# A change to a kernel

A Trainium2 kernel in raw Bass. Each change is traced through the code before it is run; then its result is given, and at the end why.

## The inputs

From the reference program:

~~~python
D_MODEL = 1024
BATCH = 1
SEQ = 512
DEPTH = 2
DEC_BATCH = 8
DEC_SEQ = 16
PAST_LEN = 256
CHUNK = 64
N_A = DEPTH // 2
N_B = DEPTH - N_A
HEAD_A = 64
H_A = D_MODEL // HEAD_A
LORA_DECAY = 64
LORA_AAA = 64
LORA_GATE = 128
HEAD_B = 64
H_B = D_MODEL // HEAD_B
D_B = H_B * HEAD_B
D_FF = -(-8 * D_MODEL // (3 * 256)) * 256
QBLK = 128
RMS_EPS = 1e-5
GN_EPS = 64e-5
SCALE = HEAD_B ** -0.5
F32 = jnp.float32
kernel_name = 'rwkv7_fox_yoco_stream_step'
_drawn_inputs = setup_inputs
def setup_inputs(seed: int = 0) -> dict:
    key = jax.random.key(seed)
    ks = iter(jax.random.split(key, 48))
    nrm = lambda shape, scale: scale * jax.random.normal(next(ks), shape, jnp.float32)
    uni = lambda shape, lo, hi: jax.random.uniform(next(ks), shape, jnp.float32, lo, hi)
    D = D_MODEL
    return {
        'x_prompt': nrm((BATCH, SEQ, D), 1.0),
        'x_sample': nrm((DEC_BATCH, DEC_SEQ, D), 1.0),
        'state_shift': nrm((N_A, DEC_BATCH, D), 1.0),
        'state_wkv': nrm((N_A, DEC_BATCH, H_A, HEAD_A, HEAD_A), 0.5),
        'cache_k': nrm((DEC_BATCH, PAST_LEN, H_B, HEAD_B), 1.0),
        'cache_v': nrm((DEC_BATCH, PAST_LEN, H_B, HEAD_B), 1.0),
        'cache_logf': jax.nn.log_sigmoid(uni((DEC_BATCH, PAST_LEN, H_B), 1.0, 4.0)),
        'ln1_g': 1.0 + nrm((DEPTH, D), 0.02),
        'ln2_g': 1.0 + nrm((DEPTH, D), 0.02),
        'w_gate': nrm((DEPTH, D, D_FF), D ** -0.5),
        'w_up': nrm((DEPTH, D, D_FF), D ** -0.5),
        'w_down': nrm((DEPTH, D_FF, D), D_FF ** -0.5),
        'mu': uni((N_A, 6, D), 0.0, 1.0),
        'w_r': nrm((N_A, D, D), D ** -0.5),
        'w_k': nrm((N_A, D, D), D ** -0.5),
        'w_v': nrm((N_A, D, D), D ** -0.5),
        'w_o': nrm((N_A, D, D), D ** -0.5),
        'w0': uni((N_A, D), -5.0, 1.0),
        'w1': nrm((N_A, D, LORA_DECAY), D ** -0.5),
        'w2': nrm((N_A, LORA_DECAY, D), 0.1 * LORA_DECAY ** -0.5),
        'a0': nrm((N_A, D), 0.5),
        'a1': nrm((N_A, D, LORA_AAA), D ** -0.5),
        'a2': nrm((N_A, LORA_AAA, D), 0.1 * LORA_AAA ** -0.5),
        'g1': nrm((N_A, D, LORA_GATE), D ** -0.5),
        'g2': nrm((N_A, LORA_GATE, D), LORA_GATE ** -0.5),
        'k_k': 0.85 + nrm((N_A, D), 0.02),
        'k_a': 1.0 + nrm((N_A, D), 0.02),
        'r_k': nrm((N_A, H_A, HEAD_A), 0.1),
        'lnx_g': 1.0 + nrm((N_A, D), 0.02),
        'lnx_b': nrm((N_A, D), 0.02),
        'kv_g': 1.0 + nrm((D,), 0.02),
        'w_kvf': nrm((D, 2 * D_B + H_B), D ** -0.5),
        'b_f': uni((H_B,), 1.0, 4.0),
        'w_q': nrm((N_B, D, D_B), D ** -0.5),
        'w_ob': nrm((N_B, D_B, D), D_B ** -0.5),
        'final_g': 1.0 + nrm((D,), 0.02),
    }
def setup_inputs(seed=0):
    import zlib
    import numpy as np
    out = dict(_drawn_inputs(seed))
    spreads = {}
    factors = {'ln2_g': 2.987,
     'w1': 8.0,
     'w2': 8.0,
     'k_k': 8.794,
     'k_a': 2.703,
     'lnx_g': 4.817,
     'lnx_b': 4.442,
     'kv_g': 2.771,
     'final_g': 8.655,
     'cache_k': 3.299,
     'cache_v': 2.954,
     'cache_logf': 8.0}
    for name, (base, spread) in spreads.items():
        noise = np.random.default_rng([zlib.crc32(name.encode()), seed]).standard_normal(out[name].shape)
        drawn = base * np.exp(spread * noise) if base else spread * noise
        out[name] = __import__('jax').numpy.asarray(drawn.astype(out[name].dtype))
    for name, factor in factors.items():
        out[name] = (out[name] * factor).astype(out[name].dtype)
    return out
~~~

## The kernel

This version passes the check below. Parts that the changes do not touch are left out, as marked.

~~~python
import numpy as np
D = 1024
P = 128
NF = D // P
TP = 512
NS = 8
TS = 16
T = TP + NS * TS
HALF = T // 2
NT = T // P
NPT = TP // P
HD = 64
NH = D // HD
PAST = 256
FFT = (12, 10)
CW = 256
EXT = TP + 1 + NS * (TS + 1)
LEVELS = (2, 4, 8, 16, 32, 64)
SAMPLE_LEVELS = 3
TABLE = {}
# ... lines 21 to 28 stand in the diff
VECTORS = ("ln1_0", "ln1_1", "ln2_0", "ln2_1", "mu0", "mu1", "mu2", "mu3", "mu4", "mu5", "w0", "a0", "k_k", "k_a",
           "r_k", "kv_g", "final_g", "lnx_g", "lnx_b")
NV = len(VECTORS)
def tables():
    t = np.zeros((P, TABLE_W), np.float32)
    def put(name, a):
        lo, hi = TABLE[name]
        t[:, lo:hi] = a
    row, col = np.arange(P)[:, None], np.arange(P)[None, :]
# ... lines 38 to 44 left out
    put("pair", (row % 2 == 0) & (col == row + 1))
    lv = np.zeros((P, len(LEVELS), P // 2))
    for n, m in enumerate(LEVELS):
        first = np.array([c for c in range(P) if c % (2 * m) < m])[None, :]
        lv[:, n] = (row // (2 * m) == first // (2 * m)) & (row % (2 * m) >= m)
    put("level", lv.reshape(P, -1))
    keep = np.ones(T)
# ... lines 52 to 69 stand in the diff
    return m.reshape(P, NS * P)
def chunk_stream():
    full = NF * CW
    s = []
    for w in ("w_r", "w_lora", "w_k", "w_v", "w_o"):
        s += [(w, n, full) for n in range(1 if w == "w_lora" else D // CW)]
    def ffn(layer):
        out, at = [], 0
# ... lines 78 to 87 left out
def build(nc, src, dst):
    from concourse import mybir
    F32, F32R = mybir.dt.float32, mybir.dt.float32r
    ALU, ACT, AX = mybir.AluOpType, mybir.ActivationFunctionType, mybir.AxisListType
    MUL, ADD, SUB, MAX = ALU.mult, ALU.add, ALU.subtract, ALU.max
    GAMMA = float(np.exp(-0.5))
    start = 16512
    class Space:
        def __init__(self, at, end):
            self.at, self.end = at, end
        def __call__(self, name, shape, dt=F32, rows=P):
            size = 4 * int(np.prod(shape))
            assert self.at + size <= self.end, (name, self.at + size - self.end)
            t = nc.alloc_sbuf_tensor_at(name, [rows, *shape], dt, offset=self.at)
            self.at += (size + 31) // 32 * 32
            return t
# ... lines 104 to 119 left out
    v_tok = fixed("v_tok", [NT, D])
# ... lines 121 to 125 left out
    work_at = fixed.at
    rings_at = 229344 - 4 * 6 * NF * CW
# ... lines 128 to 138 left out
    split_f = work("split_f", [2, T])
# ... lines 140 to 178 left out
    slot_size = 4 * NF * CW
    def in_ring(part):
        return Space(rings_at + part, 229344)
    ring0 = in_ring(0)
    s_ar = ring0("s_ar", [2, 2, NS * TS])
    s_from = ring0("s_from", [2, 2, NS * TS], rows=HD)
    inv_n = ring0("inv_n", [2, NT, P])
    inv_t = in_ring(2 * slot_size - 4 * 2 * NT * P)("inv_t", [2, 2, NT, P])
    bk_tok = in_ring(4 * slot_size - 4 * 2 * NT * P)("bk_tok", [2, NT, 2, P])
    off = in_ring(4 * slot_size + 4 * 2 * NT * P)("off", [2, 2, NT, P])
    key_t = Space(rkv_at, rkv_end)("key_t", [NF, T])
    query_t = Space(rkv_at + 4 * NF * T, rkv_end)("query_t", [NF, T])
# ... lines 191 to 221 stand in the diff
        return table[0:rows, lo:hi]
    def col(name, k):
        n = VECTORS.index(name)
        return vec[:, n, k:k + 1]
    ident = tab("ident")
    def pair_of(bank, rows=P, n=HALF):
        return ps[0:rows, bank:bank + 2, 0:n]
# ... lines 229 to 231 left out
    def S(name):
        if name not in semaphores:
            semaphores[name] = nc.alloc_semaphore(name)
        return semaphores[name]
    bank_filled = [nc.alloc_semaphore(f"bank{b}_filled") for b in range(8)]
    bank_read = [nc.alloc_semaphore(f"bank{b}_read") for b in range(8)]
    uses, owner, place = [0] * 8, [None] * 8, {}
    def take(key, bank, width=1):
        waits = sorted({owner[b] for b in range(bank, bank + width) if owner[b] is not None})
        place[key] = (bank, uses[bank], waits)
        uses[bank] += 1
        for b in range(bank, bank + width):
            owner[b] = (bank, uses[bank])
    def claim(pe, key):
        for bank, n in place[key][2]:
            pe.wait_ge(bank_read[bank], n)
        return place[key][0]
    def fill(mm, key):
        mm.then_inc(bank_filled[place[key][0]], 1)
    def filled(eng, key):
        bank, n, _ = place[key]
        eng.wait_ge(bank_filled[bank], n + 1)
        return bank
    def read(ins, key):
        ins.then_inc(bank_read[place[key][0]], 1)
    def emptied(eng, key):
        bank, n, _ = place[key]
        eng.wait_ge(bank_read[bank], n + 1)
    def emptied_at(*key):
        bank, n, _ = place[key]
        return bank_read[bank], n + 1
    def filled_at(*key):
        bank, n, _ = place[key]
        return bank_filled[bank], n + 1
    stream = chunk_stream()
    first_of = {}
    for n, (w, i, _) in enumerate(stream):
        first_of.setdefault(w, n)
    C_R, C_L, C_K, C_V, C_O = (first_of[w] for w in ("w_r", "w_lora", "w_k", "w_v", "w_o"))
    C_KV, C_F, C_Q, C_OB = (first_of[w] for w in ("w_kv", "w_f", "w_q", "w_ob"))
# ... lines 272 to 313 left out
    for k, step, hh in ((4, "s_from", 0), (6, "s_pre", 0), (7, "s_u", 0), (9, "s_out", 0),
                        (10, "s_state", 0), (13, "s_state", 1)):
# ... lines 316 to 325 left out
        for hh in range(2):
# ... lines 327 to 353 left out
    for c in range(C_O + 1, C_O + 4):
        for q in range(4):
            take(("lin", c, q), (c + 1) % 2 * 4 + q)
    ffn_plan(0)
    take(("rms", 2), 6, 2)
    for c in range(C_KV, C_KV + 4):
        lin_plan(c)
    for c in range(C_KV + 4, C_KV + 8):
        lin_plan(c, 3)
# ... lines 363 to 382 stand in the diff
    take(("rms", 4), 6, 2)
    USERS = ["r", "w", "a", "g", "k", "v", "o", "ffn0", "kv", "q", "ob", "ffn1"]
    use = {n: i for i, n in enumerate(USERS)}
    def x_of(user):
        return (y_hi, y_lo) if user in ("w", "g") else (x_hi, x_lo)
    class Chain:
        def __init__(self, eng, name):
            self.eng, self.sem, self.n = eng, S(name), 0
        def mark(self, ins):
            ins.then_inc(self.sem, 1)
# ... lines 393 to 398 left out
    def load_chunk(sp, c):
        w, i, n = stream[c]
        if c >= 2:
            sp.wait_ge(S("w_lo_made"), c - 1)
        sp.dma_start(raw[:, c % 2, 0:n], src[w][i]).then_inc(S(f"raw{c % 2}_in"), 16)
# ... lines 404 to 424 left out
    def make_hi(act, c):
        n = stream[c][2]
        act.wait_ge(S(f"raw{c % 2}_in"), 16 * (c // 2 + 1))
        if c >= 2:
            wait_chunk_used(act, c - 2)
        act.activation(w_hi[:, c % 2, 0:n], raw[:, c % 2, 0:n], ACT.Copy).then_inc(S("w_hi_made"), 1)
    def make_lo(dve, c):
        n = stream[c][2]
        dve.wait_ge(S("w_hi_made"), c + 1)
        dve.tensor_tensor(w_lo[:, c % 2, 0:n], raw[:, c % 2, 0:n], w_hi[:, c % 2, 0:n].bitcast(F32), SUB) \
           .then_inc(S("w_lo_made"), 1)
# ... lines 436 to 446 left out
    LAST_CHUNKS = {"r": C_L - 1, "k": C_V - 1}
# ... lines 448 to 462 left out
    def pe_by_tiles(pe, c, user, k0, k1):
        last = LAST_CHUNKS.get(user) == c
# ... lines 465 to 508 left out
    def pe_pair(pe, key, c, width, user, m0=0):
# ... lines 510 to 512 left out
        bank = claim(pe, key)
# ... lines 514 to 522 left out
    def act_x_hi(act, user, k, source, source_made):
        act.wait_ge(*source_made)
        before = [u for u in USERS[:use[user]] if x_of(u)[0] is x_of(user)[0]]
        if before and before[-1] in RELEASED and k < NF - 1:
            act.wait_ge(S("tile_released"), (NF - 1) * RELEASED.index(before[-1]) + k + 1)
        elif before:
            act.wait_ge(*user_end[before[-1]])
        act.activation(x_of(user)[0][:, k, :], source, ACT.Copy).then_inc(S("x_hi_made"), 1)
    def dve_x_lo(dve, user, k, source):
        xh, xl = x_of(user)
        dve.wait_ge(S("x_hi_made"), 8 * use[user] + k + 1)
        dve.tensor_tensor(xl[:, k, :], source, xh[:, k, :].bitcast(F32), SUB).then_inc(S("x_lo_made"), 1)
# ... lines 535 to 554 left out
        bank = claim(pe, ("rms", j))
# ... lines 556 to 564 left out
        bank = filled(dve, ("rms", j))
# ... lines 566 to 676 left out
        bank = filled(dve, key)
# ... lines 678 to 733 left out
        key = ("low", m)
        bank = filled(act, key)
# ... lines 736 to 742 left out
    def pool_first(pool, chain):
# ... lines 744 to 746 left out
        for k in range(NF):
            pool.wait_ge(S("normed"), k + 1)
            for prompt in (True, False):
                x = xn[:, k, :]
                ins = pool.tensor_tensor(plain(diff[:, k, :], prompt), tokens(x, prompt, 0), tokens(x, prompt, 1), SUB)
# ... lines 752 to 756 left out
    def dve_first(dve, chain):
        dve_rms(dve, 0, chain, rms_inv0, rms_tmp0, squares0[:, 0, :])
        dve.wait_ge(S("vectors_in"), 16)
        for k in range(NF):
            for prompt in (True, False):
                ins = dve.scalar_tensor_tensor(tokens(xn[:, k, :], prompt, 1), plain(h[:, k, :], prompt),
                                               col("ln1_0", k), plain(rms_inv0[:, :], prompt), MUL, MUL)
            ins.then_inc(S("normed"), 1)
# ... lines 765 to 779 left out
        dve.reciprocal(low_g[:, :], low_g[:, :]).then_inc(S("low_g_made"), 1)
# ... lines 781 to 783 left out
        for hh in range(2):
# ... lines 785 to 800 left out
    def dve_mixes(dve, mi, k0, k1):
        user, mu = MIXES[mi]
        for k in range(k0, k1 + 1):
            e = 8 * mi + k
            if k < k1:
                dve.wait_ge(S("differed"), k + 1)
                if e >= 2:
                    dve.wait_ge(S("x_lo_made"), e - 1)
                for prompt in (True, False):
                    ins = dve.scalar_tensor_tensor(plain(mix_f[:, e % 2, :], prompt), plain(diff[:, k, :], prompt),
                                                   col(f"mu{mu}", k), tokens(xn[:, k, :], prompt, 1), MUL, ADD)
# ... lines 812 to 821 stand in the diff
            bank = filled(act, ("lin", c, q))
            nt = min(2, NT - 2 * q)
            read(act.activation(v_tok[:, 2 * q:2 * q + nt, n * CW:(n + 1) * CW],
                                ps[:, bank, 0:nt * CW].rearrange("p (t n) -> p t n", t=nt), ACT.Copy), ("lin", c, q))
# ... lines 826 to 845 left out
    def flat_pair(bank, n=T):
# ... lines 847 to 852 left out
    def mixes_used(eng):
        eng.wait_ge(S("x_lo_made"), 8 * use["v"] + NF)
    def score(f, hh, u, which):
# ... lines 856 to 861 left out
        for hh in range(2):
# ... lines 863 to 881 left out
        for key, p0 in ((("zw", f), 0), (("za", f), 64)):
# ... lines 883 to 889 left out
        bank = claim(pe, ("ss", f))
# ... lines 891 to 893 left out
    def pe_grams(pe, f, hh):
        for made in ("a_made", "r_made", "b_made", "k_decayed"):
            pe.wait_ge(S(made), f + 1)
        rows = slice(hh * HD, (hh + 1) * HD)
# ... lines 898 to 903 left out
    def pe_by_token(pe, f):
        pe.wait_ge(S("rk_made"), f + 1)
        bank = claim(pe, ("bonus", f))
# ... lines 907 to 909 left out
        for j in range(3):
            bank = claim(pe, ("bk_tok", f, j))
            for n in range(2 * j, min(2 * j + 2, NT)):
                for q in range(2):
                    at = (n % 2 * 2 + q) * P
# ... lines 915 to 918 left out
        for g, (hh, _) in enumerate(GROUPS):
# ... lines 920 to 1077 left out
        for key, dst_t, n in ((("zw", f), sig_w, 0), (("za", f), gate_a, 1)):
# ... lines 1079 to 1092 left out
    def act_blocks(act, f, n):
        for g, (hh, _) in enumerate(GROUPS):
# ... lines 1095 to 1097 left out
            into, new = inv_n[:, hh, u0:u1, :], ps[:, bank, 0:(u1 - u0) * P].rearrange("p (u c) -> p u c", c=P)
# ... lines 1099 to 1134 left out
    def pool_rec(pool, i, chain):
# ... lines 1136 to 1138 left out
        if tile_of(f):
            if f:
                filled(pool, ("s_from", f - 1))
            for hh in range(2):
                ins = pool.tensor_scalar(s_ar[:, hh, :, :], ar[:, f % 2, :, TP:T], tab("head")[:, hh:hh + 1], 1.0, MUL, MUL)
# ... lines 1144 to 1264 left out
        bank = filled(dve, ("ss", f))
# ... lines 1266 to 1285 left out
    def dve_prepare(dve, f, k, chain):
        part = T // 4
        if 1 <= k <= 4:
            x = sig_w[:, (k - 1) * part:k * part]
            ins = dve.reciprocal(x, x)
# ... lines 1291 to 1308 left out
        elif 7 <= k <= 10:
            x = gate_a[:, (k - 7) * part:(k - 6) * part]
            ins = dve.reciprocal(x, x)
# ... lines 1312 to 1329 left out
        for g, (hh, part) in enumerate(GROUPS):
# ... lines 1331 to 1347 left out
    def dve_states(dve, f, k, chain):
        for step, n in STEPS[k]:
# ... lines 1350 to 1359 left out
            elif step == "out":
# ... lines 1361 to 1363 left out
                for hh in range(2):
                    rows = slice(hh * HD, (hh + 1) * HD)
                    ins = dve.scalar_tensor_tensor(state_p[rows, hh, :], ps[rows, bank, rows], decays[rows, f % 3, n:n + 1],
# ... lines 1367 to 1375 left out
        if k in (8, 11):
# ... lines 1377 to 1383 left out
            dve.tensor_tensor(spread[:, 0, :, :], su_tok[:, hh, :].unsqueeze(1).broadcast_to([P, NS, HD]),
                              tab("stream").unsqueeze(2).broadcast_to([P, NS, HD]), MUL).then_inc(S("spread_made"), 1)
    def dve_centre(dve, f, chain):
# ... lines 1387 to 1392 left out
        dve.tensor_tensor(groups, groups, stats[:, 0, :].unsqueeze(2).broadcast_to([P, 2 * NT, HD]), SUB).then_inc(S("y_centred"), 1)
        emptied(dve, ("bonus", f))
        filled(dve, ("s_state", f))
        dve.tensor_tensor(s_v[:, :].rearrange("p (t h i) -> p t h i", t=NT, h=2),
                          v_tok[:, :, f * P:(f + 1) * P].rearrange("p t (h i) -> p t h i", h=2),
                          bonus[:, f % 3, :, :].unsqueeze(3).broadcast_to([P, NT, 2, HD]), MUL).then_inc(S("sv_made"), 1)
    def dve_output(dve, f, k):
# ... lines 1400 to 1407 left out
        else:
            emptied(dve, ("sv_t", f))
            bank = filled(dve, ("zg", f))
            read(dve.tensor_tensor(halves(out_f), halves(out_f), pair_of(bank), MUL), ("zg", f))
    def pe_fox(pe):
        pe_rms(pe, 2, squares)
        for c in range(C_KV, C_KV + 4):
            pe_features(pe, c, "kv")
        for c in range(C_KV + 4, C_KV + 8):
            pe_tokens(pe, c, "kv")
# ... lines 1418 to 1485 stand in the diff
        for c in range(C_KV, C_KV + 4):
            make_hi(act, c + 1)
            act_feature_groups(act, c, c - C_KV, key_t)
        for c in range(C_KV + 4, C_KV + 8):
            make_hi(act, c + 1)
            act_token_groups(act, c, c - C_KV - 4)
        make_hi(act, C_Q)
        act_norm_split(act, "q")
# ... lines 1494 to 1544 stand in the diff
        for c in range(C_KV, C_KV + 8):
            make_lo(dve, c + 1)
        make_lo(dve, C_Q)
        bank = filled(dve, ("f",))
        read(dve.tensor_scalar(halves(logf[:, :]), pair_of(bank, 2 * NH), b_f[0:2 * NH, :], None, ADD), ("f",))
# ... lines 1550 to 1554 left out
        dve.tensor_tensor(log_e[:, :], log_e[:, :], logf[:, :], MAX).then_inc(S("f_abs_made"), 1)
        dve.wait_ge(S("f_exp_made"), 1)
        dve.tensor_scalar(log_u[:, :], log_e[:, :], 1.0, None, ADD).then_inc(S("f_u_made"), 1)
# ... lines 1558 to 1567 left out
        dve.tensor_tensor(logf[:, :], logf[:, :], log_l[:, :], SUB).then_inc(S("logf_made"), 1)
# ... lines 1569 to 1572 left out
        def one(n):
            return tab("ones", 2 * NH)[:, 0:1].broadcast_to([2 * NH, n])
        dve.wait_ge(S("log_past_in"), 16)
        dve.tensor_tensor_scan(c_new[:, 0:TP], one(TP), logf[:, 0:TP], 0.0, MUL, ADD)
        for s in range(NS):
            ins = dve.tensor_tensor_scan(c_past[:, s, :], one(PAST), log_past[:, s, :], 0.0, MUL, ADD)
        chain(ins)
# ... lines 1580 to 1645 stand in the diff
            sp.dma_start(dst["state_p"][f, rows, :], state_p[rows, hh, :]).then_inc(S("state_p_stored"), 16)
    block = nc.Block()
    with block:
        @block.sync
        def _(sp):
            early = TABLE["ones"][1]
            sp.dma_start(table[:, 0:early], src["table"][:, 0:early]).then_inc(S("ones_in"), 16)
            for n in range(NF // 2):
                sp.dma_start(h[:, 2 * n:2 * n + 2, :], src["x"][:, 2 * n:2 * n + 2, :]).then_inc(S(f"x{n}_in"), 16)
            sp.dma_start(vec[:, :, :], src["vec"]).then_inc(S("vectors_in"), 16)
            sp.dma_start(shift_tab[:, :, :], src["shift"]).then_inc(S("shift_tab_in"), 16)
            load_chunk(sp, 0)
            sp.dma_start(b_f[0:2 * NH, :], src["b_f"]).then_inc(S("tables_in"), 16)
            sp.dma_start(table[:, early:], src["table"][:, early:]).then_inc(S("tables_in"), 16)
# ... lines 1660 to 1665 left out
            for f in range(2):
                if f:
                    sp.wait_ge(S("low_wa2_in"), 16 * f)
                sp.dma_start(low_wa2[:, f, :], src["low_wa2"][f]).then_inc(S("low_wa2_in"), 16)
            sp.dma_start(state_s[:, :, :], src["state"][0]).then_inc(S("state_s_in"), 16)
            for f in range(NF):
                if f + 2 < NF:
                    filled(sp, ("za", f))
                    sp.wait_ge(S("low_wa2_in"), 16 * (f + 2))
                    sp.dma_start(low_wa2[:, f % 2, :], src["low_wa2"][f + 2]).then_inc(S("low_wa2_in"), 16)
# ... lines 1676 to 1679 left out
                sp.dma_start(low_g2[:, f % 2, :], src["low_g2"][f]).then_inc(S("low_g2_in"), 16)
# ... lines 1681 to 1683 left out
                if f:
# ... lines 1685 to 1687 left out
                    sp.dma_start(state_s[:, :, :], src["state"][f]).then_inc(S("state_s_in"), 16)
# ... lines 1689 to 1693 left out
            sp.dma_start(h[:, :, :], src["x"]).then_inc(S("x_again_in"), 16)
# ... lines 1695 to 1702 left out
            for c in range(C_O + 2, C_OB):
                load_chunk(sp, c)
                if c == C_Q:
# ... lines 1706 to 1708 left out
                    sp.dma_start(dst["k"], key_t[:, :, :]).then_inc(S("kv_stored"), 16)
                if c == C_Q + 1:
                    for q in range(3):
                        emptied(sp, ("lin", C_F - 1, q))
# ... lines 1713 to 1735 stand in the diff
                sp.wait_ge(S("y_made"), k + 1)
                sp.dma_start(dst["y"][:, k, :], h[:, k, :]).then_inc(S("y_stored"), 16)
            sp.wait_ge(S("y_stored"), 16 * NF)
# ... lines 1739 to 1741 left out
        def _(pool):
# ... lines 1743 to 1749 left out
        def _(act):
# ... lines 1751 to 1770 left out
        def _(pe):
# ... lines 1772 to 1789 left out
        def _(dve):
# ... lines 1791 to 1858 left out
def unpack_outputs(o):
    def rows(a):
# ... lines 1861 to 1873 left out
def kernel(**inputs):
# ... lines 1875 to 1879 left out
    arrays, src, dst = {}, {}, {}
    for name, a in packed.items():
        arrays[f"in_{name}"] = a
        src[name] = nc.dram_tensor(f"in_{name}", a.shape, mybir.dt.from_np(a.dtype), kind="ExternalInput").ap()
    for name, shape in OUTPUTS.items():
        dst[name] = nc.dram_tensor(f"out_{name}", shape, mybir.dt.float32, kind="ExternalOutput").ap()
# ... lines 1886 to 1888 left out
~~~

## The check

Each version is built for the chip and then run in the instruction-level simulator with its race detector on. The run must end, and the outputs must be finite and agree with the reference within bounds. A version can fail by a data race, a semaphore race, a deadlock, NaN or inf, wrong values, a read of memory that it has not written, or a refusal by the build. The simulator fills memory that was never written with NaN and refuses most reads of bytes that still belong to an earlier tile.

## Change 1, to the kernel above

~~~diff
--- before.py
+++ after.py
@@ -21,8 +21,8 @@
 _at = 0
 for _name, _n in (("ident", P), ("ones", P), ("head_ones", P), ("strict_p", P), ("incl_p", P), ("strict_s", P),
                   ("incl_s", P), ("pair", P), ("level", 64 * len(LEVELS)), ("keep", T), ("causal", P),
-                  ("stream", NS), ("head", 2), ("is_q", 1), ("is_k", 1), ("neg_k", 1),
-                  ("head_row", NH), ("eps_gn", 1), ("log_shift", 1)):
+                  ("stream", NS), ("head", 2),
+                  ("eps_gn", 1), ("log_shift", 1)):
     TABLE[_name] = (_at, _at + _n)
     _at += _n
 TABLE_W = _at
@@ -52,18 +52,14 @@
     keep[0:TP:P] = 0
     keep[TP::TS] = 0
     put("keep", keep[None, :])
-    put("causal", np.where(col <= row, 0.0, -1e30))
+    put("causal", np.where(col <= row, 0.0, 1e30))
     put("stream", row // TS == np.arange(NS)[None, :])
     put("head", row // HD == np.arange(2)[None, :])
-    put("is_q", row < NH)
-    put("is_k", (row >= NH) & (row < 2 * NH))
-    put("neg_k", -1.0 * ((row >= NH) & (row < 2 * NH)))
-    put("head_row", (row % NH == np.arange(NH)[None, :]) & (row < 2 * NH))
     put("eps_gn", 64e-5)
     put("log_shift", 12 * np.log(2.0))
     return t
 def sample_mask():
-    m = np.full((P, NS, P), -1e30, np.float32)
+    m = np.full((P, NS, P), 1e30, np.float32)
     for q in range(TS):
         for s in range(NS):
             m[q::TS, s, s * TS:s * TS + q + 1] = 0.0
@@ -191,31 +187,34 @@
     past = Space(rkv_end, arena_at)
     past_k = past("past_k", [2, NF, PAST])
     past_v = past("past_v", [2, PAST // P, D])
-    logf = Space(work_at + 4 * 6 * T, rings_at)("logf", [T], rows=2 * NH)
+    o_tok = past("o_tok", [2, P])
     log_e = Space(work_at, rings_at)("log_e", [T], rows=2 * NH)
     log_m = Space(work_at + 4 * T, rings_at)("log_m", [T], rows=2 * NH)
     log_u = Space(work_at + 8 * T, rings_at)("log_u", [T], rows=2 * NH)
     log_l = Space(work_at + 12 * T, rings_at)("log_l", [T], rows=2 * NH)
-    q_stream = Space(work_at, rings_at)("q_stream", [NF * P + 2 * P])
-    c_key = Space(work_at + 8 * T, rings_at)("c_key", [T], rows=2 * NH)
-    c_query = Space(work_at + 12 * T, rings_at)("c_query", [T], rows=2 * NH)
-    fox = Space(work_at + 4 * 7 * T, rings_at)
+    fox = Space(work_at, work_at + 4 * 6 * T)
+    key_decay = fox("key_decay", [2, 2, TP])
+    past_decay = fox("past_decay", [2, PAST + P])
+    prob2 = fox("prob2", [2, TP])
+    fox = Space(work_at + 4 * 6 * T, rings_at)
+    logf = fox("logf", [T], rows=2 * NH)
     c_new = fox("c_new", [T], rows=2 * NH)
     s_mask = fox("s_mask", [NS, P])
-    c_stream = fox("c_stream", [NH, TS], rows=2 * NH)
+    low = fox("low", [3, 2])
+    row_sum = fox("row_sum", [3, 2])
+    row_inv = fox("row_inv", [6, 2])
     log_past = in_ring(0)("log_past", [NS, PAST], rows=2 * NH)
-    ring1 = in_ring(slot_size)
-    c_key_h = ring1("c_key_h", [2, TP], rows=2 * NH)
-    q_head = ring1("q_head", [2, TP])
+    q_stream = in_ring(slot_size)("q_stream", [NS, NF, 2 * TS])
     c_past = in_ring(2 * slot_size)("c_past", [NS, PAST], rows=2 * NH)
     ring3 = in_ring(3 * slot_size)
-    prob = ring3("prob", [3, TP])
-    neg_max = ring3("neg_max", [4])
-    row_sum = ring3("row_sum", [4])
-    row_inv = ring3("row_inv", [4])
+    prob0 = ring3("prob0", [2, TP])
+    prob1 = ring3("prob1", [2, TP])
     ring5 = in_ring(5 * slot_size)
-    prob_t = ring5("prob_t", [2, TP])
-    o_sample = ring5("o_sample", [NF, NS * TS])
+    prob_t = ring5("prob_t", [2, 2, TP])
+    probs = (prob0, prob1, prob2)
+    decay_prompt = nc.dram_tensor("decay_prompt", (NH, TP), F32, kind="Internal").ap()
+    decay_rows = nc.dram_tensor("decay_rows", (NH * TS, P), F32, kind="Internal").ap()
+    decay_past = nc.dram_tensor("decay_past", (NH * TS, NS, PAST), F32, kind="Internal").ap()
     ps = nc.alloc_psum_tensor("ps", [P, 8, 512], F32)
     def tab(name, rows=P):
         lo, hi = TABLE[name]
@@ -363,20 +362,30 @@
     take(("f",), (C_F % 2) * 4, 2)
     for c in range(C_Q, C_Q + 4):
         lin_plan(c)
-    ITEMS = [("s", s, half) for s in range(NS) for half in range(2)] + [("p", hd, n) for hd in range(NH) for n in range(NPT)]
-    NI, NSI = len(ITEMS), 2 * NS
+    UNITS = [u for g in range(NF)
+             for u in (("p", g, 3), ("s", g, 0), ("p", g, 2), ("s", g, 1), ("p", g, 1), ("p", g, 0))]
+    NU = len(UNITS)
+    unit = {u: i for i, u in enumerate(UNITS)}
+    LAST_SAMPLE = unit["s", NS - 1, 1]
+    def unit_keys(i):
+        kind, _, n = UNITS[i]
+        return PAST + P if kind == "s" else (n + 1) * P
+    def is_sample(i):
+        return UNITS[i][0] == "s"
     def out_key(i):
-        return ("out", i) if i < NSI else ("out_p", ITEMS[i][1] // 2)
-    def ends_tile(i):
-        return i >= NSI and (i - NSI) % (2 * NPT) == 2 * NPT - 1
-    for i in range(NI + 3):
-        if i < NI:
-            take(("score", i), i % 4)
-        if 2 <= i < NI + 2:
-            take(("prob", i - 2), 4 + i % 2)
-        if i >= 3 and out_key(i - 3) not in place:
-            n = i - 3 if i - 3 < NSI else ITEMS[i - 3][1] // 2
-            take(out_key(i - 3), 6 + n % 2)
+        kind, a, n = UNITS[i]
+        return ("out_s", a, n) if kind == "s" else ("out_p", a)
+    def o_t_at(i):
+        return unit["s", i // 6, 0] if i % 6 == 5 else unit["s", i // 6 - 1, 1] if i % 6 == 3 and i > 6 else None
+    for i in range(NU + 4):
+        if i < NU:
+            take(("score", i), i % 2 * 2, 1 if is_sample(i) else 2)
+        if 2 <= i < NU + 2:
+            take(("prob", i - 2), 4, 1 if is_sample(i - 2) else 2)
+        if 3 <= i < NU + 3 and out_key(i - 3) not in place:
+            take(out_key(i - 3), 7 if is_sample(i - 3) else 6)
+        if o_t_at(i) is not None:
+            take(("o_t", o_t_at(i)), 5)
     for c in range(C_OB, C_OB + 4):
         lin_plan(c)
     ffn_plan(1)
@@ -812,10 +821,10 @@
                 ins.then_inc(S("mixed"), 1)
             if k > k0:
                 dve_x_lo(dve, user, k - 1, mix_f[:, (e - 1) % 2, :])
-    def act_feature_groups(act, c, n, dst_t):
+    def act_feature_groups(act, c, n, dst_t, scale=1.0):
         for q in range(4):
             bank = filled(act, ("lin", c, q))
-            read(act.activation(dst_t[:, 2 * n + q // 2, q % 2 * HALF:(q % 2 + 1) * HALF], ps[:, bank, 0:HALF], ACT.Copy),
+            read(act.activation(dst_t[:, 2 * n + q // 2, q % 2 * HALF:(q % 2 + 1) * HALF], ps[:, bank, 0:HALF], ACT.Copy, scale=scale),
                  ("lin", c, q))
     def act_token_groups(act, c, n):
         for q in range(3):
@@ -1418,68 +1427,71 @@
         pe_pair(pe, ("f",), C_F, P, "kv")
         for c in range(C_Q, C_Q + 4):
             pe_features(pe, c, "q")
-        for i in range(NI + 3):
-            if i < NI:
+        for i in range(NU + 4):
+            if i < NU:
                 pe_scores(pe, i)
-            if 2 <= i < NI + 2:
-                key = ("prob", i - 2)
-                pe.wait_ge(S("prob_normed"), i - 1)
+            if 2 <= i < NU + 2:
+                pe_prob_t(pe, i - 2)
+            if 3 <= i < NU + 3:
+                pe_out(pe, i - 3)
+            j = o_t_at(i)
+            if j is not None:
+                key = ("o_t", j)
+                emptied(pe, out_key(j))
                 bank = claim(pe, key)
-                for b in range(item_keys(i - 2) // P):
-                    mm = pe.transpose(ps[:, bank, b * P:(b + 1) * P], prob[:, (i - 2) % 3, b * P:(b + 1) * P], ident)
-                fill(mm, key)
-            if i >= 3:
-                pe_out(pe, i - 3)
-    def item_keys(i):
-        return PAST + P if i < NSI else (ITEMS[i][2] + 1) * P
+                fill(pe.transpose(ps[:, bank, 0:P], o_tok[:, UNITS[j][2], :], ident), key)
     def pe_scores(pe, i):
-        kind, a, n = ITEMS[i]
+        kind, a, n = UNITS[i]
         bank = claim(pe, ("score", i))
         if kind == "s":
-            fs = range(4 * n, 4 * n + 4)
-            rows = c_stream[:, 8 * n:8 * n + 8, :]
             pe.wait_ge(S(f"past_k{a % 2}_in"), 16 * (a // 2 + 1))
-            pe.wait_ge(S("q_stream_made"), a + 1)
-            pe.wait_ge(S("c_stream_made"), a + 1)
-            for f in fs:
-                pe.matmul(ps[:, bank, 0:PAST], q_stream[:, f * P:(f + 1) * P], past_k[:, a % 2, f, :], start=f == fs[0], stop=False)
-            pe.matmul(ps[:, bank, 0:PAST], rows, c_past[:, a, :], start=False, stop=True)
-            for f in fs:
-                pe.matmul(ps[:, bank, PAST:PAST + P], q_stream[:, f * P:(f + 1) * P], key_t[:, f, TP:T], start=f == fs[0], stop=False)
-            mm = pe.matmul(ps[:, bank, PAST:PAST + P], rows, c_key[:, TP:T], start=False, stop=True)
+            pe.wait_ge(S("q_stream_made"), 1)
+            for keys, of in ((slice(0, PAST), past_k[:, a % 2, :, :]), (slice(PAST, PAST + P), key_t[:, :, TP:T])):
+                for f4 in range(4):
+                    f = 4 * n + f4
+                    mm = pe.matmul(ps[32 * f4:32 * f4 + 32, bank, keys], q_stream[:, a, f, :], of[:, f, :], start=True, stop=True)
         else:
             keys = (n + 1) * P
-            pe.wait_ge(S("q_head_made"), a + 1)
-            pe.matmul(ps[:, bank, 0:keys], q_head[:, a % 2, n * P:(n + 1) * P], key_t[:, a // 2, 0:keys], start=True, stop=False)
-            mm = pe.matmul(ps[:, bank, 0:keys], c_query[:, n * P:(n + 1) * P], c_key_h[:, a % 2, 0:keys], start=False, stop=True)
+            for hh in range(2):
+                rows = slice(hh * HD, (hh + 1) * HD)
+                mm = pe.matmul(ps[:, bank + hh, 0:keys], query_t[rows, a, n * P:(n + 1) * P], key_t[rows, a, 0:keys], start=True, stop=True)
         fill(mm, ("score", i))
+    def pe_prob_t(pe, i):
+        key = ("prob", i)
+        pe.wait_ge(S("prob_made"), i + 1)
+        bank = claim(pe, key)
+        for hh in range(1 if is_sample(i) else 2):
+            for b in range(unit_keys(i) // P):
+                mm = pe.transpose(ps[:, bank + hh, b * P:(b + 1) * P], probs[i % 3][:, hh, b * P:(b + 1) * P], ident)
+        fill(mm, key)
     def pe_out(pe, i):
-        kind, a, n = ITEMS[i]
+        kind, a, n = UNITS[i]
         key = out_key(i)
-        opens = i < NSI or (i - NSI) % (2 * NPT) == 0
-        bank = claim(pe, key) if opens else place[key][0]
+        bank = claim(pe, key) if kind == "s" or n == NPT - 1 else place[key][0]
         emptied(pe, ("prob", i))
         if kind == "s":
             pe.wait_ge(S(f"past_v{a % 2}_in"), 16 * (a // 2 + 1))
-            for f4 in range(4):
-                f = 4 * n + f4
-                for b in range(3):
+            for b in range(3):
+                for f4 in range(4):
+                    f = 4 * n + f4
                     v = past_v[:, a % 2, b, f * P:(f + 1) * P] if b < 2 else v_tok[:, SAMPLE, f * P:(f + 1) * P]
-                    mm = pe.matmul(ps[:, bank, 32 * f4:32 * f4 + 32], v, prob_t[:, i % 2, b * P + 32 * f4:b * P + 32 * f4 + 32],
+                    mm = pe.matmul(ps[32 * f4:32 * f4 + 32, bank, 0:P], prob_t[:, i % 2, 0, b * P + 32 * f4:b * P + 32 * f4 + 32], v,
                                    start=b == 0, stop=b == 2)
         else:
-            out = ps[a % 2 * HD:(a % 2 + 1) * HD, bank, n * P:(n + 1) * P]
             for b in range(n + 1):
-                mm = pe.matmul(out, v_tok[:, b, a * HD:(a + 1) * HD], prob_t[:, i % 2, b * P:(b + 1) * P], start=b == 0, stop=b == n)
-        if i < NSI or ends_tile(i):
+                for hh in range(2):
+                    out = ps[hh * HD:(hh + 1) * HD, bank, n * P:(n + 1) * P]
+                    mm = pe.matmul(out, v_tok[:, b, a * P + hh * HD:a * P + (hh + 1) * HD], prob_t[:, i % 2, hh, b * P:(b + 1) * P],
+                                   start=b == 0, stop=b == n)
+        if kind == "s" or n == 0:
             fill(mm, key)
         else:
             mm.then_inc(S("pv_done"), 1)
     def out_done(i):
-        if i < NSI or ends_tile(i):
+        kind, a, n = UNITS[i]
+        if kind == "s" or n == 0:
             return filled_at(*out_key(i))
-        m = i - NSI
-        return S("pv_done"), m - m // (2 * NPT) + 1
+        return S("pv_done"), (NPT - 1) * a + NPT - n
     def act_fox(act, chain):
         act_rms(act, 2, chain, squares, rms_inv, rms_tmp)
         act_norm_split(act, "kv")
@@ -1494,51 +1506,56 @@
         for c in range(C_Q, C_Q + 4):
             if c + 1 < C_OB:
                 make_hi(act, c + 1)
-            act_feature_groups(act, c, c - C_Q, query_t)
+            act_feature_groups(act, c, c - C_Q, query_t, -HD ** -0.5)
             if c == C_Q:
                 act.wait_ge(S("f_abs_made"), 1)
                 act.activation(log_e[:, :], log_e[:, :], ACT.Exp, scale=-1.0).then_inc(S("f_exp_made"), 1)
                 act.wait_ge(S("f_u_made"), 1)
                 act.activation(log_l[:, :], log_u[:, :], ACT.Ln).then_inc(S("f_ln_made"), 1)
-        for i in range(NI + 5):
-            if i < NI:
-                n = item_keys(i)
-                key = ("score", i)
-                act.wait_ge(S("max_made"), i + 1)
-                if i >= 3:
-                    filled(act, ("prob", i - 3))
-                read(act.activation(prob[:, i % 3, 0:n], ps[:, place[key][0], 0:n], ACT.Exp, bias=neg_max[:, i % 4:i % 4 + 1],
-                                    accum_out=row_sum[:, i % 4:i % 4 + 1]), key)
-            if 2 <= i < NI + 2:
+        act.wait_ge(S("q_stream_made"), 1)
+        for i in range(NU + 5):
+            if i < NU:
+                n = unit_keys(i)
+                emptied(act, ("score", i))
+                for hh in range(1 if is_sample(i) else 2):
+                    ins = act.activation(probs[i % 3][:, hh, 0:n], probs[i % 3][:, hh, 0:n], ACT.Exp, scale=-1.0,
+                                         bias=low[:, i % 3, hh:hh + 1], accum_out=row_sum[:, i % 3, hh:hh + 1])
+                ins.then_inc(S("exp_made"), 1)
+            if 2 <= i < NU + 2:
                 j = i - 2
-                n, key = item_keys(j), ("prob", j)
+                n, key = unit_keys(j), ("prob", j)
                 bank = filled(act, key)
                 if j >= 2:
                     act.wait_ge(*out_done(j - 2))
-                read(act.activation(prob_t[:, j % 2, 0:n], ps[:, bank, 0:n], ACT.Copy), key)
-            if i == NSI + 4:
-                filled(act, ("score", NSI - 1))
+                heads = 1 if is_sample(j) else 2
+                read(act.activation(prob_t[:, j % 2, 0:heads, 0:n], ps[:, bank:bank + heads, 0:n], ACT.Copy), key)
+            if i == 14:
                 make_hi(act, C_OB)
-            j = i - 4
-            if 0 <= j < NSI:
-                _, s, half = ITEMS[j]
-                key = ("out", j)
+            j = i - 3
+            if 0 <= j < NU:
+                kind, a, n = UNITS[j]
+                if kind == "s":
+                    key = out_key(j)
+                    bank = filled(act, key)
+                    act.wait_ge(S("prob_made"), j + 1)
+                    read(act.activation(o_tok[:, n, :], ps[:, bank, 0:P], ACT.Copy, scale=row_inv[:, j % 6, 0:1]), key)
+                elif n == 0:
+                    key = out_key(j)
+                    bank = filled(act, key)
+                    read(act.activation(query_t[:, a, 0:TP], ps[:, bank, :], ACT.Copy), key)
+            j = o_t_at(i)
+            if j is not None:
+                _, s, half = UNITS[j]
+                key = ("o_t", j)
                 bank = filled(act, key)
                 for pp in range(2):
-                    v = ps[pp * HD:(pp + 1) * HD, bank, 0:P].rearrange("p (f c) -> p f c", f=4)[:, :, pp * TS:(pp + 1) * TS]
-                    ins = act.activation(o_sample[pp * HD:(pp + 1) * HD, 4 * half:4 * half + 4, s * TS:(s + 1) * TS], v, ACT.Copy)
+                    rows = slice(pp * HD, (pp + 1) * HD)
+                    v = ps[rows, bank, 0:P].rearrange("p (f c) -> p f c", f=4)[:, :, pp * TS:(pp + 1) * TS]
+                    ins = act.activation(query_t[rows, 4 * half:4 * half + 4, TP + s * TS:TP + (s + 1) * TS], v, ACT.Copy)
                 read(ins, key)
-            elif NSI <= j < NI and ends_tile(j):
-                f = ITEMS[j][1] // 2
-                key = ("out_p", f)
-                bank = filled(act, key)
-                if f == 0:
-                    emptied(act, ("out", NSI - 1))
-                if f >= 2:
-                    act.wait_ge(S("x_lo_made"), 8 * use["ob"] + f - 1)
-                act.activation(split_f[:, f % 2, TP:T], o_sample[:, f, :], ACT.Copy)
-                read(act.activation(split_f[:, f % 2, 0:TP], ps[:, bank, :], ACT.Copy), key)
-                act_x_hi(act, "ob", f, split_f[:, f % 2, :], emptied_at(*key))
+        for f in range(NF):
+            emptied(act, ("o_t", LAST_SAMPLE))
+            act_x_hi(act, "ob", f, query_t[:, f, :], emptied_at("out_p", f))
     def dve_fox(dve, chain):
         dve_rms(dve, 2, chain, rms_inv, rms_tmp, squares[:, 0, :])
         dve_norm_split(dve, "kv", "kv_g")
@@ -1580,66 +1597,62 @@
         for s in range(NS):
             at = slice(TP + s * TS, TP + (s + 1) * TS)
             ins = dve.tensor_tensor_scan(c_new[:, at], one(TS), logf[:, at], c_past[:, s, PAST - 1:PAST], MUL, ADD)
-        chain(ins)
-        dve.tensor_scalar(c_query[:, :], c_new[:, :], tab("is_q", 2 * NH), tab("is_k", 2 * NH), MUL, ADD)
-        dve.tensor_scalar(c_key[:, :], c_new[:, :], tab("neg_k", 2 * NH), tab("is_q", 2 * NH), MUL, ADD)
-        chain(dve.tensor_scalar(c_past[:, :, :], c_past[:, :, :], tab("neg_k", 2 * NH), tab("is_q", 2 * NH), MUL, ADD))
-        dve.wait_ge(S("s_mask_in"), 16)
-        for i in range(NI + 6):
-            if i < NI:
-                kind, a, n = ITEMS[i]
-                key = ("score", i)
-                if kind == "s" and n == 0:
-                    if a:
-                        filled(dve, ("score", i - 1))
-                    dve.tensor_tensor(c_stream[:, :, :], c_query[:, TP + a * TS:TP + (a + 1) * TS].unsqueeze(1).broadcast_to([2 * NH, NH, TS]),
-                                      tab("head_row", 2 * NH).unsqueeze(2).broadcast_to([2 * NH, NH, TS]), MUL) \
-                       .then_inc(S("c_stream_made"), 1)
-                if i == NSI - 1:
-                    dve_q_head(dve, 0)
-                if kind == "p" and n == 0 and a + 1 < NH:
-                    if a:
-                        filled(dve, ("score", i - 1))
-                    dve_q_head(dve, a + 1)
-                keys = item_keys(i)
+        ins.then_inc(S("decay_made"), 1)
+        for i in range(NU + 1):
+            if i < NU:
+                kind, a, n = UNITS[i]
+                key, keys = ("score", i), unit_keys(i)
                 bank = filled(dve, key)
-                last = ps[:, bank, keys - P:keys]
-                if i >= 4:
-                    emptied(dve, ("score", i - 4))
-                chain(dve.tensor_tensor(last, last, s_mask[:, a, :] if kind == "s" else tab("causal"), ADD))
-                dve.tensor_reduce(neg_max[:, i % 4:i % 4 + 1], ps[:, bank, 0:keys], AX.X, MAX, negate=True).then_inc(S("max_made"), 1)
-            if 1 <= i <= NI:
-                j = i - 1
-                keys = item_keys(j)
-                emptied(dve, ("score", j))
-                chain(dve.reciprocal(row_inv[:, j % 4:j % 4 + 1], row_sum[:, j % 4:j % 4 + 1]))
-                dve.tensor_scalar(prob[:, j % 3, 0:keys], prob[:, j % 3, 0:keys], row_inv[:, j % 4:j % 4 + 1], None, MUL) \
-                   .then_inc(S("prob_normed"), 1)
-            if i == NSI + 6:
+                if i >= 3:
+                    filled(dve, ("prob", i - 3))
+                dve.wait_ge(S("decay_masked"), i + 1)
+                for hh in range(1 if kind == "s" else 2):
+                    decay = past_decay[:, n, :] if kind == "s" else key_decay[:, a % 2, hh, 0:keys]
+                    ins = dve.tensor_tensor_reduce(probs[i % 3][:, hh, 0:keys], ps[:, bank + hh, 0:keys], decay, 1.0, 3e38, ADD, ALU.min,
+                                                   accum_out=low[:, i % 3, hh:hh + 1])
+                read(ins, key)
+            j = i - 1
+            if j >= 0:
+                keys = unit_keys(j)
+                heads = 1 if is_sample(j) else 2
+                dve.wait_ge(S("exp_made"), j + 1)
+                ins = dve.reciprocal(row_inv[:, j % 6, 0:heads], row_sum[:, j % 3, 0:heads])
+                if not is_sample(j):
+                    chain(ins)
+                    for hh in range(2):
+                        ins = dve.tensor_scalar(probs[j % 3][:, hh, 0:keys], probs[j % 3][:, hh, 0:keys], row_inv[:, j % 6, hh:hh + 1], None, MUL)
+                ins.then_inc(S("prob_made"), 1)
+            if i == 16:
                 make_lo(dve, C_OB)
-            j = i - 5
-            if NSI <= j < NI and ends_tile(j):
-                f = ITEMS[j][1] // 2
-                dve_x_lo(dve, "ob", f, split_f[:, f % 2, :])
-    def dve_q_head(dve, a):
-        dve.tensor_scalar(q_head[:, a % 2, :], query_t[:, a // 2, 0:TP], tab("head")[:, a % 2:a % 2 + 1], HD ** -0.5, MUL, MUL)
-        dve.tensor_scalar(c_key_h[:, a % 2, :], c_key[:, 0:TP], tab("head_row", 2 * NH)[:, a:a + 1], None, MUL) \
-           .then_inc(S("q_head_made"), 1)
+        for f in range(NF):
+            dve_x_lo(dve, "ob", f, query_t[:, f, :])
     def pool_fox(pool, chain):
         pool.wait_ge(S("logf_made"), 1)
         for q in range(4):
             emptied(pool, ("lin", C_OB - 1, q))
-        chain(pool.memset(q_stream[:, :], 0.0))
-        for s in range(NS):
-            if s:
-                filled(pool, ("score", 2 * s - 1))
-            for pp in range(2):
-                for half in range(2):
-                    at = half * 4 * P + pp * TS
-                    v = q_stream[pp * HD:(pp + 1) * HD, at:at + 4 * (P + 2 * TS)].rearrange("p (a b) -> p a b", a=4)[:, :, 0:TS]
-                    ins = pool.tensor_scalar(v, query_t[pp * HD:(pp + 1) * HD, 4 * half:4 * half + 4, TP + s * TS:TP + (s + 1) * TS],
-                                             HD ** -0.5, 1.0, MUL, MUL)
-            ins.then_inc(S("q_stream_made"), 1)
+        pool.wait_ge(S("w_lo_made"), C_OB)
+        chain(pool.memset(q_stream[:, :, :, :], 0.0))
+        for pp in range(2):
+            rows = slice(pp * HD, (pp + 1) * HD)
+            ins = pool.tensor_copy(q_stream[rows, :, :, pp * TS:(pp + 1) * TS],
+                                   query_t[rows, :, TP:T].rearrange("p f (s t) -> p s f t", s=NS))
+        ins.then_inc(S("q_stream_made"), 1)
+        pool.wait_ge(S("q_stream_made"), 1)
+        pool.wait_ge(S("s_mask_in"), 16)
+        for i in range(NU):
+            kind, a, n = UNITS[i]
+            if kind == "s":
+                pool.wait_ge(S(f"past_decay{n}_in"), 32 * (a + 1))
+                new = past_decay[:, n, PAST:]
+                ins = pool.tensor_tensor(new, new, s_mask[:, a, :], ADD)
+            else:
+                if n == NPT - 1:
+                    pool.wait_ge(S(f"key_decay{a % 2}_in"), 16 * (a // 2 + 1))
+                else:
+                    emptied(pool, ("score", unit["p", a, n + 1]))
+                last = key_decay[:, a % 2, :, n * P:(n + 1) * P]
+                ins = pool.tensor_tensor(last, last, tab("causal").unsqueeze(1).broadcast_to([P, 2, P]), ADD)
+            ins.then_inc(S("decay_masked"), 1)
     def store_state_p(sp, f):
         for hh in range(2):
             rows = slice(hh * HD, (hh + 1) * HD)
@@ -1713,23 +1726,43 @@
                     sp.dma_start(dst["v"], v_tok[:, :, :]).then_inc(S("kv_stored"), 16)
             sp.wait_ge(*user_end["q"])
             sp.dma_start(log_past[:, :, :], src["past_logf"]).then_inc(S("log_past_in"), 16)
-            for s in range(NS + 1):
-                if s < NS:
-                    if s >= 2:
-                        filled(sp, ("score", 2 * s - 3))
-                    sp.dma_start(past_k[:, s % 2, :, :], src["past_k"][s]).then_inc(S(f"past_k{s % 2}_in"), 16)
-                if s == 0:
-                    sp.dma_start(s_mask[:, :, :], src["s_mask"]).then_inc(S("s_mask_in"), 16)
-                else:
-                    v = s - 1
-                    if v >= 2:
-                        sp.wait_ge(*out_done(2 * v - 3))
-                    sp.dma_start(past_v[:, v % 2, :, :], src["past_v"][v]).then_inc(S(f"past_v{v % 2}_in"), 16)
-                if s == 1:
+            def load_past(s):
+                if s >= 2:
+                    filled(sp, ("score", unit["s", s - 2, 1]))
+                sp.dma_start(past_k[:, s % 2, :, :], src["past_k"][s]).then_inc(S(f"past_k{s % 2}_in"), 16)
+                if s >= 2:
+                    sp.wait_ge(*out_done(unit["s", s - 2, 1]))
+                sp.dma_start(past_v[:, s % 2, :, :], src["past_v"][s]).then_inc(S(f"past_v{s % 2}_in"), 16)
+            sp.wait_ge(S("decay_made"), 1)
+            sp.dma_start(decay_prompt, c_new[0:NH, 0:TP]).then_inc(S("decay_prompt_stored"), 16)
+            sp.dma_start(decay_rows.rearrange("(h q) n -> h q n", q=TS), c_new[0:NH, TP:T].unsqueeze(1).broadcast_to([NH, TS, P]))               .then_inc(S("decay_stored"), 16)
+            for streams in (slice(0, 2), slice(2, NS)):
+                past_rows = c_past[0:NH, streams, :].rearrange("h s n -> h (s n)")
+                sp.dma_start(decay_past[:, streams, :].rearrange("(h q) s n -> h q (s n)", q=TS),
+                             past_rows.unsqueeze(1).broadcast_to([NH, TS, past_rows.shape[1]])).then_inc(S("decay_stored"), 16)
+            load_past(0)
+            sp.dma_start(s_mask[:, :, :], src["s_mask"]).then_inc(S("s_mask_in"), 16)
+            sp.wait_ge(S("decay_prompt_stored"), 16)
+            for g in range(NF):
+                if g >= 2:
+                    emptied(sp, ("score", unit["p", g - 2, 0]))
+                sp.dma_start(key_decay[:, g % 2, :, :], decay_prompt[2 * g:2 * g + 2, :].unsqueeze(0).broadcast_to([P, 2, TP]))                   .then_inc(S(f"key_decay{g % 2}_in"), 16)
+                if g == 0:
+                    sp.wait_ge(S("decay_stored"), 48)
+                for half in range(2):
+                    heads = slice(half * P, (half + 1) * P)
+                    if g:
+                        emptied(sp, ("score", unit["s", g - 1, half]))
+                        sp.wait_ge(S(f"past_decay{half}_in"), 32 * g)
+                    sp.dma_start(past_decay[:, half, 0:PAST], decay_past[heads, g, :]).then_inc(S(f"past_decay{half}_in"), 16)
+                    sp.dma_start(past_decay[:, half, PAST:], decay_rows[heads, :]).then_inc(S(f"past_decay{half}_in"), 16)
+                if g + 1 < NS:
+                    load_past(g + 1)
+                if g == 0:
                     sp.wait_ge(S("logf_made"), 1)
                     sp.dma_start(dst["logf"], logf[0:NH, :]).then_inc(S("logf_stored"), 16)
-            load_chunk(sp, C_OB)
-            filled(sp, ("score", NI - 1))
+                    load_chunk(sp, C_OB)
+            filled(sp, ("score", LAST_SAMPLE))
             for c in range(C_OB + 1, len(stream)):
                 load_chunk(sp, c)
             for k in range(NF):
~~~

### Trace

1. Hunks in order.
 - Table: drops is_q, is_k, neg_k and head_row; the mask constants turn to +1e30.
 - Buffers: adds key_decay, past_decay, prob0/1/2, o_tok, low, row_sum and row_inv; q_stream, prob_t and logf are re-declared; three Internal DRAM tensors are new.
 - Plan: 48 UNITS replace ITEMS. Score uses banks 0-3, prob 4-5, o_t 5, out_p 6, out_s 7.
 - act_feature_groups gains a scale.
 - PE: scores, transposes, outputs and the o_t transposes.
 - Act: exp in SBUF, output copies, x_hi taken from query_t.
 - DVE: tensor_tensor_reduce with min, reciprocal, scaling.
 - Pool: q_stream built once, decay masks.
 - SP: decay stores and loads, past loads, earlier C_OB load.

2. Space.
 - work_at: key_decay 2·2·512·4 = 8192, past_decay 2·384·4 = 3072, prob2 4096. The sum is 15360 = 4·6·640, exactly the Space's end.
 - The next fox: logf 2560, c_new 2560, s_mask 4096, low 32, row_sum 32, row_inv 64. It ends at work_at+24704; the old end was 17920+2560+4096+1024 = 25600. It fits.
 - Rings: q_stream 8·8·32·4 = 8192 is one slot, prob0+prob1 8192 is one slot, and prob_t 8192 ends exactly at 229344.
 - past now needs 16384+16384+1024 = 33792 before arena_at. The line that sets arena_at is left out, so that total cannot be formed.

3. Do the new overlays meet live bytes? key_decay covers log_e to log_l, but SP writes it only after `sp.wait_ge(S("decay_made"), 1)`, and the DVE raises that after the logf work and scans. q_stream is slot 1, which the old c_key_h at slot_size also used; Pool waits `w_lo_made` at C_OB. prob0 is first written after score 0 is filled, and score 0 follows every q matmul in PE order. The old overlay (log_past 0, c_past 2, prob 3, prob_t 5, slot 4 free) suits an even C_OB with raw 0-1, w_hi 2-3, w_lo 4-5. Then load_chunk(C_OB) writes log_past, dead after decay_made. make_hi at i == 14 writes c_past, whose DMA reads SP closed with `sp.wait_ge(S("decay_stored"), 48)`, reached through past_decay, Pool, DVE and Act. C_OB+1 overwrites q_stream only after `filled(sp, ("score", LAST_SAMPLE))`. Closed.

4. Sign and layout. query_t holds -q/8, so PSUM holds -q·k/8. Adding c_key gives the negated logit up to the row constant c_query, which softmax cancels. Masked keys add 1e30, low is the row minimum, and `scale=-1.0, bias=low` gives exp(low - x), at most 1. In a sample unit, row 32·f4+16·pp+t belongs to head 8·half+2·f4+pp; decay_past's "(h q)" rows from half·128 give (h-8·half)·16+q, the same row. sample_mask repeats every 16 rows. c_new for samples starts from the c_past end. The values agree.

5. PE reads query_t without q_head_made; who orders that? Unit 0 claims banks 0 and 1, which waits for the last lin reads there. Act copies the q chunks in order and is strict FIFO, by the Trainium skill's PSUM page. Tile 0 comes from chunk C_Q's groups 0 and 1, earlier than whichever late q chunk owned those banks. Tiles 6 and 7 serve units from 36; by then prob, out_p and out_s have claimed banks 4-7, and q_stream_made, which followed `emptied(pool, ("lin", C_OB - 1, q))`, has passed. Ordered.

6. Score rotation. Per group the order is p3,s0,p2,s1,p1,p0, so even units take banks 0-1 and odd ones 2 or 2-3. A prompt unit writes hh 0 to bank and hh 1 to bank+1. Its two row tiles therefore never share a bank, which the PSUM page forbids at one time. The claim of unit i waits for the DVE's `read(ins, key)` of unit i-2. The last increments of bank_read before the scores came from Act, but each later score increment follows a claim that waited on them, so no count can be met by the wrong increment.

7. probs[i%3], low and row_sum. The DVE at i=3 waits `filled(dve, ("prob", 0))`, after the transposes of unit 0, themselves after prob_made 1 and exp. At i=24 it waits for prob 21, at 47 for 44. Act's exp at i+3 waits emptied(score i+3), later than the DVE's reciprocal of i. row_inv has six slots: slot j is rewritten in DVE iteration j+7 after exp_made j+7, in Act's iteration j+6, past the read at j+3. The row_inv read after the reciprocal is covered by `chain(ins)`. Sample rows are left unnormalised, then scaled by row_inv on the same 128 rows.

8. Banks 4-5. A prompt prob owns both, a sample one only 4. o_t is taken at i=5 (unit 1), 9 (unit 3), 11, 15, ..., 47 (unit 43) and 51 (unit 45); PE's range of 52 and Act's of 53 both reach 51. At i=5 the owner of bank 5 is prob 2, so PE waits bank_read[4]. The next prompt prob waits owners of both banks, including o_t's read. Can it lock? PE at 5 waits for Act's out_s copy of unit 1 at Act iteration 4, which needs only PE iteration 4. Act at 5 then takes o_t. No cycle.

9. Outputs. In bank 6, each n opens its 128 columns with b == 0, hh 0 and 1 lying in different quadrants, and only one n is open at a time. A later `start` clears bits but keeps finished data, as the PSUM page states. In bank 7, four column tiles at 0/32/64/96 each accumulate b=0..2 in their own quadrant; the TensorE page allows these starts. pv_done is 3a+4-n: 1,2,3 for a=0 and 22,23,24 for a=7, matching one increment per n=3,2,1. Act waits out_done(j-2) before reusing prob_t. query_t[:, a, 0:TP] is overwritten after out_p is filled, past that tile's scores; sample columns only after q_stream_made. o_tok[n] is rewritten after Act has seen its o_t filled.

10. Masks in place. For n=3 Pool waits the DMA; for n=2 it waits emptied of p3, and so down, so each block is masked only after wider units have read it unmasked. SP reloads key_decay for g after p(g-2,0) is emptied, and past_decay after s(g-1,half) plus 32·g. Both past_decay DMAs must land before 32·(a+1) passes.

11. SP's order: could it block? At g=1, load_past(2) waits for the output of unit 3, in PE iteration 6. Unit 6 needs key_decay for g=1, issued first. At g=2, key_decay is issued after unit 5 is emptied, then past_decay waits units 7 and 9, and load_past(3) the output of unit 9 in PE iteration 12. Unit 12 needs only that key_decay. At g=7 the pattern repeats and load_past is skipped. make_lo at DVE i=16 needs make_hi at Act 14, which needs only earlier DVE work.

12. Operand legality. tensor_tensor_reduce has one PSUM input and one SBUF input, and its output is in SBUF. Pool touches only SBUF. SBUF DMA sources keep partitions in dim 0 with zero-step broadcasts. Whether the builder takes min with accum_out, the Trainium skill does not say.

13. Weighing: no printed line leads to a fault. The remaining risks are arena_at's room for o_tok and the builder's view of the min reduction. The riskiest new access is PE reading query_t directly; the claim on lin-owned banks, with Act's order, closes it. The forecast is a pass.

Verdict before the run: it passes the check (chance of passing: 77 in 100).

### Result

The version passed the check.

## Why change 1 passed

A near version failed with a data race:

~~~text
RaceCondition: Serialization hazard (Pool instruction with Q7 core 0 reading SBUF partitions 64-79 then Pool instruction with Q7 core 4 reading SBUF partitions 64-79): the earlier instruction is Pool instruction #234 and engine Pool is only synchronized with Pool instructions through #232 when the current instruction issues; two Q7 cores both reading, or both writing, the same 16 SBUF partitions at the same time can corrupt data and hang the Pool engine (seen on trn2 hardware). Make the Pool engine wait for the earlier instruction's completion before it issues the current one.
Earlier instruction:
[cut]
~~~

From that version to this one:

~~~diff
--- before.py
+++ after.py
@@ -1544,5 +1544,5 @@
                     bank = filled(act, key)
                     read(act.activation(query_t[:, a, 0:TP], ps[:, bank, :], ACT.Copy), key)
-            j = o_t_at(i - 1) if i else None
+            j = o_t_at(i)
             if j is not None:
                 _, s, half = UNITS[j]
@@ -1638,4 +1638,5 @@
                                    query_t[rows, :, TP:T].rearrange("p f (s t) -> p s f t", s=NS))
         ins.then_inc(S("q_stream_made"), 1)
+        pool.wait_ge(S("q_stream_made"), 1)
         pool.wait_ge(S("s_mask_in"), 16)
         for i in range(NU):
~~~

The easiest place to break was the end of `q_stream`'s construction in `pool_fox`. The `pp` = 1 copy has `rows` 64 to 127, so its cores, counted from the operand's start, put core 0 on partitions 64-79. The next Pool compute instruction is unit 0's causal mask over 128 partitions of `key_decay`, where core 4 has 64-79. The tensors differ, but the partitions are shared.

`pool.wait_ge(S("q_stream_made"), 1)` keeps this right: the increment sits on the `pp` = 1 copy, so the copy completes before any mask issues. The two copies cover disjoint halves, the memset is chained, and later masks all start at partition 0.

The near version lacks that wait; its other difference moves the Act step of `o_t_at` one iteration later and adds no Pool wait. Its message reports core 0, then core 4, both reading 64-79, with Pool unsynchronized with #234. Likely #234 is the `pp` = 1 copy and the later one the first mask. The waits for `s_mask_in` and `key_decay0_in` cover DMAs, not the copy.

The rule on two cores comes from the message; the Trainium skill's GPSIMD page adds that consecutive Pool instructions are no barrier. In the earlier kernel, the printed `pool_fox` ran only half-width `tensor_scalar` instructions after its chained memset, so that pattern did not arise there.

On a chip. No chip run of this version is shown, and a pass in the simulator leaves that open.

The trace in hindsight. The forecast was right, but no step reached the line that the near version shows to be decisive. Steps 5 to 11 closed the bank, slot and wait-cycle risks soundly. Step 12's "Pool touches only SBUF" is true but stops before asking which cores the half-start copies and full-width masks use, and step 13 ranked `query_t` as the riskiest access instead. One detail is false: step 1 lists `row_sum` and `row_inv` as added, though the earlier kernel declared both in `ring3` and the change re-declares them; nothing later rests on it. Step 2 left `arena_at` open and step 3 inferred the ring layout and an even `C_OB` from left-out lines; the pass settles that the version builds and shows no overlap fault. It also settles step 12's doubt whether the builder takes the min reduction.

To carry over. When a change lets a full-width Pool instruction follow a Pool instruction whose operand starts at partition 64, count the cores from each start and look for a wait on the earlier instruction's completion, even where the tensors differ.
